# A change to a kernel

A Trainium2 kernel in Tile. Each change is traced through the code before it is run; then its result is given, and at the end why.

## The inputs

From the reference program:

~~~python
D_MODEL = 1024
BATCH = 1
SEQ = 256
DEPTH = 2
EPS = 1e-6
ROPE_THETA = 10000.0
D_FF = 2816
CONV_K = 4
BLOCK = 128
D_MIX = 2 * D_MODEL
SSD_WIDTH = D_MIX // 2
SSD_HEAD_DIM = 64
SSD_HEADS = SSD_WIDTH // SSD_HEAD_DIM
SSD_GROUPS = 2
SSD_STATE = 128
SSD_CONV_DIM = SSD_WIDTH + 2 * SSD_GROUPS * SSD_STATE
SSD_CHUNK = 128
ML_WIDTH = D_MIX - SSD_WIDTH
ML_HEADS = 4
ML_V_DIM = ML_WIDTH // ML_HEADS
ML_QK_DIM = ML_V_DIM // 2
ML_CHUNK = 128
HY_SPLITS = (SSD_WIDTH, SSD_CONV_DIM, SSD_HEADS, ML_HEADS * ML_QK_DIM, ML_HEADS * ML_QK_DIM,
             ML_WIDTH, ML_WIDTH, ML_HEADS, ML_HEADS)
HY_IN = sum(HY_SPLITS)
ATT_HEAD_DIM = 64
ATT_HEADS = D_MODEL // ATT_HEAD_DIM
IDX_HEADS = ATT_HEADS // 2
IDX_DIM = ATT_HEAD_DIM
TOPK_MAX = 256
SA_SPLITS = (ATT_HEADS * ATT_HEAD_DIM, ATT_HEAD_DIM, ATT_HEAD_DIM, IDX_HEADS * IDX_DIM, IDX_DIM, IDX_HEADS)
SA_IN = sum(SA_SPLITS)
N_EVEN = (DEPTH + 1) // 2
N_ODD = DEPTH // 2
GRID_W = 64
NA_HEADS = 8
NA_HEAD_DIM = 64
def setup_inputs(seed=0):
    out = dict(first_inputs(seed))
    for name, value in second_inputs(seed + 1).items():
        if name != "x":
            out[name + "_2"] = value
    return out
def setup_inputs(seed=0):
    import zlib
    import numpy as np
    out = dict(_drawn_inputs(seed))
    spreads = {}
    factors = {'hy_conv_b': 2.89,
     'hy_d_skip': 3.611,
     'hy_igate_bias': 64.0,
     'hy_mlstm_norm': 3.438,
     'sa_q_norm': 8.0,
     'sa_k_norm': 8.0,
     'na_q_norm_2': 8.0,
     'na_k_norm_2': 8.0,
     'na_rpb_2': 5.971,
     'gla_gf_up_2': 2.669,
     'gla_gf_bias_2': 22.546,
     'gla_gb_bias_2': 43.04,
     'gla_out_norm_2': 3.886,
     'mla_cq_norm_2': 8.0,
     'mla_ckv_norm_2': 8.0,
     'mla_q_norm_2': 8.0,
     'mla_k_norm_2': 8.0,
     'ffn2_norm_2': 2.696,
     'gla_gb_up_2': 8.0}
    for name, (base, spread) in spreads.items():
        noise = np.random.default_rng([zlib.crc32(name.encode()), seed]).standard_normal(out[name].shape)
        drawn = base * np.exp(spread * noise) if base else spread * noise
        out[name] = __import__('jax').numpy.asarray(drawn.astype(out[name].dtype))
    for name, factor in factors.items():
        out[name] = (out[name] * factor).astype(out[name].dtype)
    return out
~~~

## The kernel

This version passes the check below. Parts that the changes do not touch are left out, as marked.

~~~python
from contextlib import ExitStack, nullcontext
import concourse.bass as bass
from concourse import mybir
F32 = mybir.dt.float32
F32R = mybir.dt.float32r
BF16 = mybir.dt.bfloat16
I32 = mybir.dt.int32
U32 = mybir.dt.uint32
AF = mybir.ActivationFunctionType
OP = mybir.AluOpType
AX = mybir.AxisListType
D = 1024
DFF = 2816
NB = DFF // 256
EPS = 1e-6
BIG = 2.0 ** 100
TAKEN = -3.4e38
C_ID, C_TRIU, C_ONES, C_CAUS, C_MF, C_MB, C_COS, C_SIN, C_INV = (
    0, 128, 256, 384, 512, 640, 768, 896, 1024)
NCONST = 1056
INV_FREQ_HEX = (
    "0000803f11f93f3f9af50f3f9be8d73e9be8a13e24d4723e8718363e778d083e"
    "cdcccc3d0e94993dc355663d15ba2c3de286013d5043c23c39ad913cf17b5a3c"
    "0ad7233cb0b9f53b9c44b83b772e8a3b373e4f3b0d691b3b2815e93a8ec9ae3a"
    "6f12833a8c94443a166a133a2617dd395fcba53914a8783953773a3972d40b39")
class Dry:
    def __getattr__(self, name):
        return self
    def __call__(self, *a, **k):
# ... lines 30 to 35 stand in the diff
    NR, NHL, LOOK, NQ = 4, 5, 3, 5
    def __init__(self, nc, tc, A, out, stages, order, es):
        self.nc, self.tc, self.A, self.out, self.es = nc, tc, A, out, es
        self.dry = order is None
        self.order = order if order is not None else []
        self.index = {}
        if not self.dry:
            for j, u in enumerate(self.order):
                self.index[u] = j
        self.made, self.used = [], 0
        self.ring, self.hold = [], None
        self.stages = stages
        P = self.pool
        self.cst = P("cst", 1)
        self.rr = P("raw", self.NR)
        self.hh = P("hh", self.NHL)
        self.ll = P("ll", self.NHL)
        self.hq = P("hq", self.NQ)
        self.nrm = P("nrm", 1)
        self.sm = P("sm", 4)
        self.psp = P("psum", 1, 1)
        self.n = 0
    def pool(self, name, bufs, psum=None, es=None):
        kw = {"space": bass.MemoryType.PSUM} if psum else {}
        return (es or self.es).enter_context(
            self.tc.tile_pool(name=name, bufs=bufs, reuse_waits="tile", **kw))
    def t(self, pool, shape, tag, dt=F32, **kw):
        self.n += 1
        return pool.tile(list(shape), dt, name=f"{tag}_{self.n}", tag=tag, **kw)
    def small(self, shape, tag, dt=F32, **kw):
        return self.t(self.sm, shape, tag, dt, **kw)
    def pj(self):
        return self.t(self.psp, [128, 512], "pj", bufs=3)
    def pa(self):
        return self.t(self.psp, [128, 512], "pa", bufs=3)
    def pb(self):
        return self.t(self.psp, [128, 512], "pb", bufs=2)
    def four(self):
        return [[self.pj(), self.pj()], [self.pj(), self.pa()]]
    copy_pins, prep_pins, prep_pin = (), (), None
    loaded = None
    def pinned(self, pins, rest=None):
        return self.after(pins.pop(0) if pins else rest)
    def prep(self):
        nc = self.nc
        parts, kstep, w, slot, pool = self.order[len(self.made)]
# ... lines 82 to 85 left out
        for name, idx, k0, nk, c0, ncol in parts:
            src = self.A[name]
            for i in idx:
                src = src[i]
            src = src[k0 * 128:(k0 + nk) * 128, c0:c0 + ncol].rearrange("(k p) n -> p k n", p=128)
            with self.after(self.loaded):
                self.loaded = nc.sync.dma_start(rv[:, :, off:off + ncol], src)
            off += ncol
        if slot:
            h, l = (self.t(getattr(self, pool), [128, 1024], tag, F32R) for tag in slot)
        else:
            h, l = self.t(self.hh, [128, 1024], "wh", F32R), self.t(self.ll, [128, 1024], "wl", F32R)
        with self.pinned(() if slot else self.copy_pins):
            nc.scalar.activation(h[:, :n], r[:, :n], AF.Copy)
        name, _, k0, _, c0, _ = parts[0]
        eng = nc.gpsimd if self.on_pool(name, k0, c0) else nc.vector
        with self.pinned(() if slot else self.prep_pins, self.prep_pin):
            eng.tensor_tensor(l[:, :n], r[:, :n], h[:, :n].bitcast(F32), op=OP.subtract)
# ... lines 104 to 110 stand in the diff
            if u not in self.index:
                self.index[u] = len(self.order)
                self.order.append(u)
            return Dry(), Dry()
        self.used = max(self.used, self.index[u] + 1)
        self.ahead(self.index[u] + 1)
        return self.made[self.index[u]]
    def ahead(self, upto):
        while len(self.made) < min(len(self.order), upto + self.LOOK):
            n = len(self.made)
            if self.hold is not None and self.order[n][3] is None and sum(self.ring[self.hold:n]) >= self.NHL:
                assert n >= upto
                return
# ... lines 124 to 138 stand in the diff
        pv = p[:, :n * 128].rearrange("p (k n) -> p k n", k=n)
        hv, lv = quad[0][:, t, 0:n, :], quad[1][:, t, 0:n, :]
        act = nc.scalar.activation(hv, pv, AF.Copy)
        dve = nc.vector.tensor_tensor(lv, pv, hv.bitcast(F32), op=OP.subtract)
        return pe, act, dve
    def kt(self, quads, k, t=None):
        q = quads[k // 4]
        t = slice(0, 2) if t is None else t
        return q[0][:, t, k % 4, :], q[1][:, t, k % 4, :]
    def rstd(self, ss, n, inv_n, tag, eps=EPS):
        nc = self.nc
        m = self.small([128, n], tag + "m")
        nc.vector.tensor_scalar(m, ss, inv_n, eps, op0=OP.mult, op1=OP.add)
        r = self.small([128, n], tag + "r")
        nc.gpsimd.tensor_tensor(r, m, self.mhalf[:, :n], op=OP.pow)
        return r
    def row(self, pool, src, n, tag, **kw):
        r = self.t(pool, [128, n], tag, **kw)
        self.nc.sync.dma_start(r, src.unsqueeze(0).to_broadcast([128, n]))
        return r
    def load_gain(self, j, first=None, src0=None):
# ... lines 160 to 162 left out
        A = self.A
        k, i = s[0], int(s[1]) if s[1].isdigit() else 0
        if s == "hy":
            src = A["mix_norm"][0]
        elif s == "sa":
            src = A["mix_norm"][1]
        elif k == "f":
            src = A["ffn_norm"][i // 2][i % 2]
        elif k == "g":
            src = A["ffn1_norm_2" if i % 2 == 0 else "ffn2_norm_2"][i // 2]
        else:
            src = A["mix_norm_2"][i]
        self.gain = self.t(self.nrm, [128, D], "gain")
        n = D if first is None else D // 2
        for o in range(0, D, n):
            if first is not None:
                self.nc.sync.dma_start(first[:, o:o + n], src0[:, o:o + n])
            self.nc.sync.dma_start(self.gain[:, o:o + n], src[o:o + n].unsqueeze(0).to_broadcast([128, n]))
        self.hT = [self.quad(), self.quad()]
    def urgent(self):
        return self.tc.high_priority(offset=self.URGENT)
    def norm(self, t, late):
        nc = self.nc
        X = self.X[t]
        at = {"pe": [], "act": [], "dve": [], "xg": []}
        def factor():
            ss, m = self.small([128, 2], "ss"), self.small([128, 2], "nm")
            for j in range(2):
                s = slice(j * 512, j * 512 + 512)
                sq = self.t(self.nrm, [128, 512], "sq", BF16)
                at["sq"] = nc.scalar.activation(sq, X[:, s], AF.Square, accum_out=ss[:, j:j + 1])
                if j == 0:
                    nc.vector.tensor_scalar(m[:, 0:1], ss[:, 0:1], 1.0 / D, EPS, op0=OP.mult, op1=OP.add)
                else:
                    nc.vector.scalar_tensor_tensor(m[:, 1:2], ss[:, 1:2], 1.0 / D, m[:, 0:1], op0=OP.mult, op1=OP.add)
            r = self.small([128, 1], "nr")
            nc.gpsimd.tensor_tensor(r, m[:, 1:2], self.mhalf[:, :1], op=OP.pow)
            return r
        def rest(r):
            for j in range(2):
                s = slice(j * 512, j * 512 + 512)
                xg = self.t(self.nrm, [128, 512], "xg", bufs=2)
                if r is None:
                    g = nc.vector.tensor_tensor(xg, X[:, s], self.gain[:, s], op=OP.mult)
# ... lines 207 to 219 left out
    def after(self, pin):
        return self.tc.issue_after(pin.ins) if pin is not None and not self.dry else nullcontext()
    feed = ()
    def fed(self):
        pin, self.feed = (self.feed[0], self.feed[1:]) if self.feed else (None, ())
        return self.after(pin)
    def proj_nat(self, hT, nk, name, idx, cols, evac, first=False):
        w = sum(c[1] for c in cols)
        step = max(s for s in (1, 2, 4, 8) if s * w <= 1024 and nk % s == 0)
        p = [self.pj(), self.pj()]
        unit = lambda k0: self.unit(*[(name, idx, k0, step, c0, n) for c0, n in cols])
        def products(k0, u, t):
            for k in range(step):
                at = self.mm3(p[t][:, :w], self.kt(hT, k0 + k, t), (u[0][:, k, :], u[1][:, k, :]),
                              k0 + k == 0, k0 + k == nk - 1)
            return at
        if first:
            self.held()
            us = [(k0, unit(k0)) for k0 in range(0, nk, step)]
            at = None
            for t in range(2):
                with self.after(at):
                    for k0, u in us:
                        last = products(k0, u, t)
                at = last
                evac(t, p[t])
            self.hold = None
            return
        for k0 in range(0, nk, step):
            u = unit(k0)
            with self.fed():
                for t in range(2):
                    products(k0, u, t)
        for t in range(2):
            evac(t, p[t])
    def proj_chan(self, hT, nk, name, idx, cols, evac):
        w = sum(c[1] for c in cols)
        nf = (w + 127) // 128
        step = max(s for s in (1, 2, 4, 8) if s * w <= 1024 and nk % s == 0)
        p = [self.pj() for _ in range(nf)]
        for k0 in range(0, nk, step):
# ... lines 261 to 269 left out
    def out_proj(self, quads, name, idx, nk, finish, slots, scale=1.0):
        nc = self.nc
        p = self.four()
        us = {}
        late = nk - len(slots)
        def products(ts, js, ks):
            for k in ks:
                if k not in us:
                    us[k] = self.unit((name, idx, k, 1, 0, 1024), slot=slots[k - late] if k >= late else None)
                u = us[k]
                for t in ts:
                    for j in js:
                        s = slice(j * 512, j * 512 + 512)
                        at = self.mm3(p[t][j], self.kt(quads, k, t), (u[0][:, 0, s], u[1][:, 0, s]), k == 0, k == nk - 1)
            return at
        products((0, 1), (0, 1), range(0, late))
        half = late + len(slots) // 2
        self.close(p, lambda t, j, n: products((t,), (j,), (range(late, half), range(half, nk))[n]), scale, finish)
    def close(self, p, products, scale, finish, copied=None):
        look, self.LOOK = self.LOOK, 0
# ... lines 290 to 323 left out
        hT, rs = self.hT, dict(self.rs)
# ... lines 325 to 334 left out
                def products(k0, u, t):
                    for k in range(2):
                        at = self.mm3(q[t], self.kt(hT, k0 + k, t), (u[0][:, k, :], u[1][:, k, :]), k0 + k == 0, k0 + k == 7)
                    return at
# ... lines 339 to 383 left out
    def hybrid(self, finish):
        nc, A, hT = self.nc, self.A, self.hT
        es = ExitStack()
        pool = self.pool("hy", 1, es=es)
        T = lambda shape, tag, dt=F32, **kw: self.t(pool, shape, tag, dt, **kw)
        W = "hy_w_in"
        triu, ident, ones = self.c[:, C_TRIU:C_TRIU + 128], self.ident, self.c[:, C_ONES:C_ONES + 128]
        b24 = T([128, 24], "b24")
        for src, o, n in (("hy_dt_bias", 0, 16), ("hy_igate_bias", 16, 4), ("hy_fgate_bias", 20, 4)):
# ... lines 393 to 471 left out
        hv = lambda ap: ap.rearrange("p (h n) -> p h n", n=64)
# ... lines 473 to 525 left out
        qT, kT = T([128, 4, 256], "qT"), T([128, 4, 256], "kT")
# ... lines 527 to 536 left out
        hn = [T([128, 1024], f"hn{t}") for t in range(2)]
# ... lines 538 to 594 left out
        yq = {}
        def z_proj(g):
            yq[g] = self.quad()
            def evz(t, p):
# ... lines 599 to 604 left out
                jk = T([128, 512], "jk", BF16)
                nc.scalar.activation(jk, y, AF.Square, accum_out=zss[t][:, g:g + 1])
                rs = self.rstd(zss[t][:, g:g + 1], 1, 1.0 / 512, "z", 4 * EPS)
# ... lines 608 to 611 left out
        def o_proj(g):
            mq[g] = self.quad()
            mrow = self.row(pool, A["hy_mlstm_norm"][0][g * 512:g * 512 + 512], 512, "row", bufs=2)
            def evo(t, p):
# ... lines 616 to 619 left out
                rs = self.rstd(hss[t][:, 2 * g:2 * g + 2], 2, 4.0 / 256, "o", 4 * EPS)
# ... lines 621 to 643 left out
        self.phase = pool
        self.out_proj([yq[0], yq[1], mq[0], mq[1]], "hy_w_out", (0,), 16, finish, [("qT", "kT"), ("v0", "v1"), ("bct", "hin"), ("cin", "xs")])
        es.close()
    def attention(self, T, banks, scores, vals, dv, y, bank, obank, ahead, late):
        nc = self.nc
        hv = lambda ap: ap.rearrange("p (h n) -> p h n", n=dv)
        n = sum(2 for t, _ in banks if t == 0)
        acc, den, Es, at = {}, {}, {}, {}
        def first(k):
# ... lines 653 to 655 left out
            S, E = scores(t, hs)
            nm = self.small([128, 2], "snm")
# ... lines 658 to 661 left out
        def second(k):
            t, hs = banks[k]
            E = Es.pop(k).rearrange("p h n -> p (h n)")
            q = bank()
            for b in range(4):
                at["T", k] = nc.tensor.transpose(q[:, b * 128:b * 128 + 128], E[:, b * 128:b * 128 + 128], self.ident)
            PT = T([128, 4, 128], "sPT", bufs=2)
# ... lines 669 to 678 left out
                    at["V", k] = nc.tensor.matmul(acc[t][:, h * dv:h * dv + dv], PT[:, j * 2 + b, :], vals(b, h), start=b == 0, stop=b == 1)
        def close(t):
            rs = den[t][:, :n]
            nc.vector.reciprocal(rs, rs)
            on = T([128, 512], "sE", bufs=2)
            nc.vector.tensor_tensor(hv(on), hv(acc[t]), rs.unsqueeze(2).to_broadcast([128, n, dv]), op=OP.mult)
            self.to_T(on, t, y)
        for k in range(len(banks) + ahead + late):
# ... lines 687 to 689 left out
            if 0 <= k < len(banks):
                second(k)
            k -= late
            if k >= 0 and (k + 1 == len(banks) or banks[k + 1][0] != banks[k][0]):
                close(banks[k][0])
        return at
    alt = False
    def rope_tables(self):
        nc, A, ident = self.nc, self.A, self.ident
        es = ExitStack()
        pool = self.pool("rp", 1, es=es)
        T = lambda shape, tag, dt=F32: self.t(pool, shape, tag, dt)
        C = lambda shape, tag, dt=F32: self.t(self.sa_out, shape, tag, dt)
        maskid = C([128, 128], "mid", BF16)
        nc.vector.tensor_scalar(maskid, ident, -BIG, None, op0=OP.mult)
        cz, cm = C([128, 256], "cz"), C([128, 256], "cm")
        caus = self.c[:, C_CAUS:C_CAUS + 128]
        for r, f in ((cz, 1.0), (cm, 1.0 / BIG)):
# ... lines 708 to 710 left out
        nc.sync.dma_start(pos, A["positions"][0].rearrange("(t p) -> p t", p=128))
# ... lines 712 to 718 left out
        cs2, sn2 = C([128, 2, 64], "cs2"), C([128, 2, 64], "sn2")
        def sine(shift, out):
# ... lines 721 to 723 left out
            nc.vector.tensor_scalar(n, n, MAGIC, None, op0=OP.subtract)
            nc.vector.tensor_scalar(nh, n, 1.0 / 1024, MAGIC, op0=OP.mult, op1=OP.add)
            nc.vector.tensor_scalar(nh, nh, MAGIC, None, op0=OP.subtract)
            nc.vector.scalar_tensor_tensor(n, nh, -1024.0, n, op0=OP.mult, op1=OP.add)
            src = ang
            for k in (C1, C2, C3):
                nc.vector.scalar_tensor_tensor(y, nh, -1024.0 * k, src, op0=OP.mult, op1=OP.add)
                nc.vector.scalar_tensor_tensor(y, n, -k, y, op0=OP.mult, op1=OP.add)
                src = y
# ... lines 733 to 736 left out
        sine(0.25, cs2[:, :, 0:32])
        sine(0.0, sn2[:, :, 32:64])
        nc.vector.tensor_copy(cs2[:, :, 32:64], cs2[:, :, 0:32])
        nc.vector.tensor_scalar(sn2[:, :, 0:32], sn2[:, :, 32:64], -1.0, None, op0=OP.mult)
        def gained(name, scale, tag):
            g = self.row(pool, A[name][0], 64, "gn")
            a, b = C([128, 2, 64], tag + "a"), C([128, 2, 64], tag + "b")
            nc.vector.scalar_tensor_tensor(a, cs2, scale, g.unsqueeze(1).to_broadcast([128, 2, 64]), op0=OP.mult, op1=OP.mult)
            for o in (0, 32):
                nc.vector.scalar_tensor_tensor(b[:, :, o:o + 32], sn2[:, :, o:o + 32], scale,
                                               g[:, 32 - o:64 - o].unsqueeze(1).to_broadcast([128, 2, 32]),
                                               op0=OP.mult, op1=OP.mult)
            return a, b
        qa, qb = gained("sa_q_norm", 0.125, "qn")
        ka, kb = gained("sa_k_norm", 1.0, "kn")
        self.tables = maskid, cs2, sn2, qa, qb, ka, kb, cz, cm
        es.close()
    def sa_in(self, j):
        slot = (f"lh{j}", f"ll{j}") if j < 3 else None
        if j < 2:
# ... lines 757 to 766 stand in the diff
        ident = self.ident
# ... lines 768 to 773 stand in the diff
        qiT = T([128, 2, 4, 128], "qiT")
        v = T([128, 2, 64], "v")
        wi = T([128, 2, 8], "wi")
        qT = T([128, 2, 8, 128], "qT")
        def rope(out, x, a, b, H, copies=1, r=None):
            tmp = T([128, 512], "rt", bufs=2)[:, :H * 64]
# ... lines 780 to 952 stand in the diff
        es = ExitStack()
        pool = self.pool("m2", 1, es=es)
        T = lambda shape, tag, dt=F32, **kw: self.t(pool, shape, tag, dt, **kw)
        g2 = lambda: T([128, 512], "g2", bufs=3)
        ident = self.ident
        W = "w_in_2"
        hv = lambda ap, n=64: ap.rearrange("p (h n) -> p h n", n=n)
        col = lambda ap: ap.unsqueeze(1)
        nag = T([128, 2], "nag")
        for j, s in enumerate(("na_q_norm_2", "na_k_norm_2")):
            for b in range(2):
                nc.sync.dma_start(nag[b * 64:b * 64 + 64, j:j + 1], col(A[s][i]))
        nc.vector.tensor_scalar(nag[:, 0:1], nag[:, 0:1], 0.125, None, op0=OP.mult)
        crow = T([128, 512], "th", bufs=4)
        for j, s in enumerate(("mla_cq_norm_2", "mla_ckv_norm_2")):
            nc.sync.dma_start(crow[:, j * 256:j * 256 + 256], A[s][i].unsqueeze(0).to_broadcast([128, 256]))
        qrow = self.row(pool, A["mla_q_norm_2"][i], 192, "qrow")
        krow = self.row(pool, A["mla_k_norm_2"][i], 192, "krow")
        nc.vector.tensor_scalar(qrow, qrow, 192.0 ** -0.5, None, op0=OP.mult)
        grow = self.row(pool, A["gla_out_norm_2"][i], 128, "grow")
# ... lines 973 to 975 left out
        for d, s in enumerate(("gf", "gb")):
            nc.sync.dma_start(gup[64 + d * 16:80 + d * 16, d * 256:d * 256 + 256], A[f"gla_{s}_up_2"][i])
            nc.sync.dma_start(gb[:, d * 2:d * 2 + 2], A[f"gla_{s}_bias_2"][i].rearrange("(f p) -> p f", p=128))
        rst = T([128, 256], "rst")
        nc.gpsimd.memset(rst, 1.0)
        nc.gpsimd.memset(hv(rst)[:, :, 0:1], 0.0)
        naT = [T([128, 4, 256], "naq"), T([128, 4, 256], "nak")]
        nav = T([128, 2, 512], "nav")
        yna = self.quad()
        na_heads = [[0, 2], [1, 3], [4, 6], [5, 7]]
        def na_proj(j):
            if j == 2:
                self.proj_nat(hT, 8, W, (i,), [(1024, 512)], lambda t, p: nc.scalar.activation(nav[:, t, :], p, AF.Copy))
                return
            def ev_na(t, p):
                sq = g2()
                nc.scalar.activation(sq, p, AF.Square)
                ss = self.small([128, 8], "nss")
                nc.vector.tensor_reduce(ss, hv(sq), axis=AX.X, op=OP.add)
                r = self.rstd(ss, 8, 1.0 / 64, "na")
                x = g2()
                nc.vector.tensor_tensor(hv(x), hv(p), r.unsqueeze(2).to_broadcast([128, 8, 64]), op=OP.mult)
                q = self.pa()
                for k in range(4):
                    nc.tensor.transpose(q[:, k * 128:k * 128 + 128], x[:, k * 128:k * 128 + 128], ident)
                nc.scalar.activation(naT[j][:, :, t * 128:t * 128 + 128], hv(q, 128), AF.Copy, scale=nag[:, j:j + 1])
            self.proj_nat(hT, 8, W, (i,), [(j * 512, 512)], ev_na, first=j == 0)
        def na_scores(t, hs):
            bias = T([128, 512], "sE", bufs=2).rearrange("p (h n) -> p h n", h=2)
            s = na_heads.index(hs)
            nc.sync.dma_start(bias, A["na_bias"][i][t][:, 2 * s:2 * s + 2, :])
            q = self.pa()
            b = slice(hs[0] % 2 * 64, hs[0] % 2 * 64 + 64)
            for j, h in enumerate(hs):
                nc.tensor.matmul(q[:, j * 256:j * 256 + 256], naT[0][b, h // 2, t * 128:t * 128 + 128], naT[1][b, h // 2, :],
                                 start=True, stop=True)
            nc.vector.tensor_tensor(bias, hv(q, 256), bias, op=OP.add)
            return bias, bias
        def na_att():
            self.attention(T, [(t, hs) for t in range(2) for hs in na_heads], na_scores,
                           lambda b, h: nav[:, b, h * 64:h * 64 + 64], 64, yna, self.pa, self.pa, 0, 0)
# ... lines 1017 to 1019 left out
        def rope(out, x, t, H):
            tmp = T([128, 2, 64], "rt", bufs=2)[:, :H, :]
            cs = self.c[:, C_COS + t * 64:C_COS + t * 64 + 64]
            sn = self.c[:, C_SIN + t * 64:C_SIN + t * 64 + 64]
            for o in (0, 32):
                nc.gpsimd.tensor_tensor(tmp[:, :, o:o + 32], x[:, :, 32 - o:64 - o],
                                        col(sn[:, o:o + 32]).to_broadcast([128, H, 32]), op=OP.mult)
            nc.vector.tensor_tensor(out, x, col(cs).to_broadcast([128, H, 64]), op=OP.mult)
            nc.vector.tensor_tensor(out, out, tmp, op=OP.add)
        def ev_low(f, p):
# ... lines 1030 to 1033 left out
            for t in range(2):
                jk = T([128, 64], "jk1", BF16)
# ... lines 1036 to 1061 left out
        def ev_c(t, p):
            ss = self.small([128, 2], "css")
            jk = T([128, 256], "jk0", BF16)
# ... lines 1065 to 1195 left out
            def ev_kv(t, p):
                pv = hv(p, 256)
                nc.vector.tensor_copy(hv(mv[:, t, half * 256:half * 256 + 256], 128), pv[:, :, 128:256])
                jk = T([128, 192], "jk3", BF16)
                for j in range(2):
                    h = half * 2 + j
                    nc.scalar.activation(jk[:, :128], pv[:, j, 0:128], AF.Square, accum_out=mss[:, t, 1, h:h + 1])
                s2 = mss[:, t, 1, half * 2:half * 2 + 2]
                nc.vector.tensor_scalar(s2, s2, krs[:, t:t + 1], None, op0=OP.add)
                r = self.rstd(s2, 2, 1.0 / 192, "uk")
                x = g2()
                for j in range(2):
                    nc.vector.scalar_tensor_tensor(x[:, j * 128:j * 128 + 128], pv[:, j, 0:128], r[:, j:j + 1], krow[:, 0:128],
                                                   op0=OP.mult, op1=OP.mult)
                    nc.vector.tensor_scalar(x[:, 256 + j * 64:320 + j * 64], kro[:, t, :], r[:, j:j + 1], None, op0=OP.mult)
                put(t, half, lambda k: x[:, k * 128:k * 128 + 128], x[:, 256:384], mk)
# ... lines 1212 to 1273 left out
        self.phase = pool
# ... lines 1275 to 1277 left out
        nc, A = self.nc, self.A
        self.X = [self.t(self.cst, [128, D], f"X{t}") for t in range(2)]
        c = self.c = self.t(self.cst, [128, NCONST], "const")
        self.ident = c[:, C_ID:C_ID + 128]
        self.mhalf = self.t(self.cst, [128, 24], "mhalf")
        nc.gpsimd.memset(self.mhalf, -0.5)
        self.zero = self.t(self.cst, [128, 128], "zero")
# ... lines 1285 to 1291 left out
        with self.after(self.norm(1, self.stages[0][0] in "fg")["act"][1]):
# ... lines 1293 to 1295 left out
        self.rs = {}
        self.setup()
        def finish(t, j):
            if j + 1 < len(self.stages):
                if t == 0:
                    self.load_gain(j + 1)
                return self.norm(t, self.stages[j + 1][0] in "fg")
# ... lines 1303 to 1323 left out
def build(nc, tc, A, out, stages=STAGES):
# ... lines 1325 to 1366 left out
    c0 = np.clip(cc[:, None] - 8, 0, 48)
# ... lines 1368 to 1379 left out
    data = {k: np.ascontiguousarray(v) for k, v in inputs.items() if k not in _SKIP}
    data.update(constants(inputs))
    arrays, A = {}, {}
    for name, a in data.items():
        arrays[f"in_{name}"] = a
        A[name] = nc.dram_tensor(f"in_{name}", a.shape, mybir.dt.from_np(a.dtype), kind="ExternalInput").ap()
# ... lines 1386 to 1390 left out
~~~

## The check

Each version is built for the chip and then run in the instruction-level simulator with its race detector on. The run must end, and the outputs must be finite and agree with the reference within bounds. A version can fail by a data race, a semaphore race, a deadlock, NaN or inf, wrong values, a read of memory that it has not written, or a refusal by the build. The simulator fills memory that was never written with NaN and refuses most reads of bytes that still belong to an earlier tile. Tile gives a tile its slot at its first write; tiles of one tag take their slots in the order in which the code first writes them, while other ready work may be reordered; a deadlock over slots is found when the kernel is built. The race detector takes semaphore waits and drains, with what follows from them, as order. Queue order serves between TensorE's matmuls and transposes, except in the row-tile case below; on another engine it does not order a compute instruction's write after an earlier compute instruction's read, whatever the distance. It also counts as data races, when nothing orders them, two engines on one PSUM bank and 32-partition quadrant, reads included; two matmuls from different row tiles of one tiling mode into one bank and quadrant; and two Pool instructions in which different Q7 cores both read or both write the same 16 partitions, the cores being counted from each operand's start partition. A wait on an engine's compute instruction covers its earlier compute instructions. Most reads of SBUF or PSUM bytes last written under another tensor's name are refused, padding included.

## Change 1, to the kernel above

~~~diff
--- before.py
+++ after.py
@@ -30,6 +30,16 @@
         return self
     def __getitem__(self, key):
         return self
+class InOrder:
+    def __init__(self, kern, eng):
+        self.kern, self.eng, self.last = kern, eng, None
+    def __getattr__(self, name):
+        fn = getattr(self.eng, name)
+        def call(*a, **k):
+            with self.kern.after(self.last):
+                self.last = fn(*a, **k)
+            return self.last
+        return call
 STAGES = ["f0", "hy", "f1", "f2", "sa", "f3", "g0", "m0", "g1", "g2", "m1", "g3"]
 class Kern:
     URGENT = 400
@@ -104,7 +114,7 @@
         self.made.append((h[:, :n].rearrange("p (k n) -> p k n", n=w), l[:, :n].rearrange("p (k n) -> p k n", n=w)))
         self.ring.append(not slot)
     def on_pool(self, name, k0, c0):
-        return name == "sa_w_in" and c0 == 512 or name == "sa_w_out" and k0 in (3, 5, 6)
+        return name == "sa_w_in" and c0 in (0, 512) or name == "sa_w_out" and k0 < 2
     def unit(self, *parts, slot=None, pool="phase"):
         u = (tuple(parts), parts[0][3], sum(p[5] for p in parts), slot, pool)
         if self.dry:
@@ -124,15 +134,15 @@
             self.prep()
     def held(self):
         self.hold = self.used
-    def mm3(self, out, a, b, start, stop):
-        mm = self.nc.tensor.matmul
+    def mm3(self, out, a, b, start, stop, mm=None):
+        mm = mm or self.nc.tensor.matmul
         mm(out, a[0], b[0], start=start, stop=False)
         mm(out, a[0], b[1], start=False, stop=False)
         return mm(out, a[1], b[0], start=False, stop=stop)
     def quad(self):
         return (self.t(self.hq, [128, 2, 4, 128], "qh", F32R), self.t(self.hq, [128, 2, 4, 128], "ql", F32R))
-    def to_T(self, src, t, quad, n=4, bank=None):
-        nc = self.nc
+    def to_T(self, src, t, quad, n=4, bank=None, nc=None):
+        nc = nc or self.nc
         p = (bank or self.pa)()
         for k in range(n):
             pe = nc.tensor.transpose(p[:, k * 128:(k + 1) * 128], src[:, k * 128:(k + 1) * 128], self.ident)
@@ -757,10 +767,10 @@
             return self.unit(("sa_w_in", (0,), j * 4, 4, 1664, 72), ("sa_w_in", (0,), j * 4, 4, 1024, 128), slot=slot, pool="sa_out")
         return self.unit(("sa_w_in", (0,), j * 2 - 4, 2, 1152, 512), slot=slot, pool="sa_out")
     def sa_w_out(self, k):
-        slot = (f"lh{k}", f"ll{k}") if k < 3 else None
+        slot = (f"lh{k - 5}", f"ll{k - 5}") if k > 4 else None
         return self.unit(("sa_w_out", (0,), k, 1, 0, 1024), slot=slot, pool="sa_out")
     def sparse(self, finish):
-        nc, A, hT = self.nc, self.A, self.hT
+        A, hT = self.A, self.hT
         es = ExitStack()
         pool = self.pool("sa", 1, es=es)
         T = lambda shape, tag, dt=F32, **kw: self.t(pool, shape, tag, dt, **kw)
@@ -768,6 +778,10 @@
         maskid, cs2, sn2, qa, qb, ka, kb, cz, cm = self.tables
         hv = lambda ap: ap.rearrange("p (h n) -> p h n", n=64)
         at = {}
+        class nc:
+            tensor, vector = InOrder(self, self.nc.tensor), InOrder(self, self.nc.vector)
+            scalar, gpsimd = self.nc.scalar, self.nc.gpsimd
+        mm, V = nc.tensor.matmul, nc.vector
         kz = T([128, 2, 2, 256], "kz")
         nc.gpsimd.memset(kz[64:128, :, 0, :], 0.0)
         nc.gpsimd.memset(kz[0:64, :, 1, :], 0.0)
@@ -780,173 +794,286 @@
             half = lambda ap: ap.rearrange("p h (o n) -> p h o n", o=2)
             wide = lambda ap: ap.unsqueeze(1).to_broadcast([128, H, 64])
             if r is None:
-                nc.vector.tensor_tensor(half(hv(tmp)), half(hv(x))[:, :, ::-1, :], half(wide(b)), op=OP.mult)
-                nc.vector.tensor_tensor(hv(x), hv(x), wide(a), op=OP.mult)
+                V.tensor_tensor(half(hv(tmp)), half(hv(x))[:, :, ::-1, :], half(wide(b)), op=OP.mult)
+                V.tensor_tensor(hv(x), hv(x), wide(a), op=OP.mult)
             else:
-                nc.vector.scalar_tensor_tensor(half(hv(tmp)), half(hv(x))[:, :, ::-1, :], r, half(wide(b)), op0=OP.mult, op1=OP.mult)
-                nc.vector.scalar_tensor_tensor(hv(x), hv(x), r, wide(a), op0=OP.mult, op1=OP.mult)
+                V.scalar_tensor_tensor(half(hv(tmp)), half(hv(x))[:, :, ::-1, :], r, half(wide(b)), op0=OP.mult, op1=OP.mult)
+                V.scalar_tensor_tensor(hv(x), hv(x), r, wide(a), op0=OP.mult, op1=OP.mult)
             two = lambda ap: ap.unsqueeze(1).to_broadcast([128, copies, H * 64])
-            return nc.vector.tensor_tensor(out, two(x), two(tmp), op=OP.add)
-        def transp(dst, src, n, name):
-            q = self.pb()
+            return V.tensor_tensor(out, two(x), two(tmp), op=OP.add)
+        def transp(src, n, bank=None):
+            q = (bank or self.pb)()
             for k in range(n):
-                pe = nc.tensor.transpose(q[:, k * 128:k * 128 + 128], src[:, k * 128:k * 128 + 128], ident)
-            at[name] = pe
-            if dst is None:
-                return q
-            nc.scalar.activation(dst, q[:, :n * 128].rearrange("p (k n) -> p k n", k=n), AF.Copy)
-        def ev_kv(t, p):
-            ts = slice(t * 128, t * 128 + 128)
+                nc.tensor.transpose(q[:, k * 128:k * 128 + 128], src[:, k * 128:k * 128 + 128], ident)
+            return q
+        def products(p, us, step, w, t, ks):
+            for k in ks:
+                h, l = us[k // step]
+                self.mm3(p[:, :w], self.kt(hT, k, t), (h[:, k % step, :], l[:, k % step, :]), k == 0, k == 7, mm)
+        def kv_norm(t, p):
             jk = T([128, 64], "jkk")
             ss = self.small([128, 1], "kss")
-            nc.scalar.activation(jk, p[:, 72:136], AF.Square, accum_out=ss)
-            r = self.rstd(ss, 1, 1.0 / 64, "k")
-            o = T([128, 2, 128], "ko", bufs=2)
-            ov = o.rearrange("p i (d n) -> p i d n", d=2)
-            for i in range(2):
-                if i == 0:
-                    rope(ov[:, 0], p[:, 0:64], cs2[:, t, :], sn2[:, t, :], 1, 2)
-                    nc.scalar.activation(wi[:, t, :], p[:, 64:72], AF.Copy, scale=8.0 ** -0.5 * 64.0 ** -0.5)
-                    nc.scalar.activation(v[:, t, :], p[:, 136:200], AF.Copy)
-                else:
-                    rope(ov[:, 1], p[:, 72:136], ka[:, t, :], kb[:, t, :], 1, 2, r)
-                q = transp(None, o[:, i, :], 1, ("k", i, t))
-                for d in range(2):
-                    b = slice(d * 64, d * 64 + 64)
-                    nc.scalar.activation(kz[b, i, d, ts], q[b, 0:128], AF.Copy)
-        def ev_qi(t, p):
-            o = T([128, 512], "qo", bufs=2)
-            rope(o.unsqueeze(1), p, cs2[:, t, :], sn2[:, t, :], 8)
-            transp(qiT[:, t], o, 4, ("i", t))
-            if t == 1:
-                nc.scalar.activation(self.small([128, 1], "ex"), self.zero[:, 0:1], AF.Exp)
-        def first_proj():
-            self.held()
-            us = [self.sa_in(j) for j in range(6)]
-            pin = None
-            for t in range(2):
-                for n, (mine, step, w, ev) in enumerate(((us[:2], 4, 200, ev_kv), (us[2:], 2, 512, ev_qi))):
-                    p = self.pj()
-                    with self.after(pin):
-                        for k in range(8):
-                            h, l = mine[k // step]
-                            last = self.mm3(p[:, :w], self.kt(hT, k, t), (h[:, k % step, :], l[:, k % step, :]), k == 0, k == 7)
-                    pin = last
-                    with self.urgent():
-                        ev(t, p)
-            self.hold = None
+            sq = nc.scalar.activation(jk, p[:, 72:136], AF.Square, accum_out=ss)
+            if t == 0:
+                with self.after(sq):
+                    nc.scalar.activation(self.small([128, 1], "ex"), self.zero[:, 0:1], AF.Exp)
+            m = self.small([128, 1], "km")
+            r = self.small([128, 1], "kr")
+            self.nc.vector.tensor_scalar(m, ss, 1.0 / 64, EPS, op0=OP.mult, op1=OP.add)
+            at["kr", t] = nc.gpsimd.tensor_tensor(r, m, self.mhalf[:, :1], op=OP.pow)
+            nc.scalar.activation(wi[:, t, :], p[:, 64:72], AF.Copy, scale=8.0 ** -0.5 * 64.0 ** -0.5)
+            nc.scalar.activation(v[:, t, :], p[:, 136:200], AF.Copy)
+            return r
+        def key(t, i, p, r):
+            o = T([128, 128], f"ko{i}", bufs=2)
+            ov = o.rearrange("p (d n) -> p d n", d=2)
+            if i == 0:
+                rope(ov, p[:, 0:64], cs2[:, t, :], sn2[:, t, :], 1, 2)
+            else:
+                rope(ov, p[:, 72:136], ka[:, t, :], kb[:, t, :], 1, 2, r)
+            return o
+        def key_T(t, i, o):
+            q = transp(o, 1, self.pa)
+            for d in range(2):
+                b = slice(d * 64, d * 64 + 64)
+                nc.scalar.activation(kz[b, i, d, t * 128:t * 128 + 128], q[b, 0:128], AF.Copy)
+        def wide(t, p, a, b):
+            o = T([128, 512], "qo", bufs=3)
+            rope(o.unsqueeze(1), p, a[:, t, :], b[:, t, :], 8)
+            return o
+        def wide_T(dst, o, bank=None):
+            q = transp(o, 4, bank)
+            nc.scalar.activation(dst, q.rearrange("p (k n) -> p k n", k=4), AF.Copy)
         mb = [T([128, 128 * (t + 1)], f"mb{t}", BF16) for t in range(2)]
-        def select(t):
+        sc = [T([128, 128 * (t + 1)], f"sc{t}") for t in range(2)]
+        def index_scores(t):
             nk = 128 * (t + 1)
             hn = 4 // (t + 1)
-            sc = T([128, nk], f"sc{t}")
+            qs = []
             for h0 in range(0, 8, hn):
-                q = self.pa()
+                q = (self.pa if h0 < 6 else self.pb)()
                 for j in range(0, hn, 2):
-                    at["x", t, h0] = nc.tensor.matmul(q[:, j * nk:j * nk + 2 * nk].rearrange("p (d n) -> p d n", d=2),
-                                                      qiT[:, t, (h0 + j) // 2, :], kz[:, 0, :, 0:nk], start=True, stop=True)
+                    mm(q[:, j * nk:j * nk + 2 * nk].rearrange("p (d n) -> p d n", d=2),
+                       qiT[:, t, (h0 + j) // 2, :], kz[:, 0, :, 0:nk], start=True, stop=True)
                 nc.scalar.activation(q, q, AF.Relu)
-                for j in range(hn):
-                    nc.vector.scalar_tensor_tensor(sc, q[:, j * nk:j * nk + nk], wi[:, t, h0 + j:h0 + j + 1],
-                                                   cz[:, 256 - nk:] if h0 + j == 0 else sc, op0=OP.mult, op1=OP.add)
-            for _ in range(8):
+                qs.append(q)
+            return qs
+        def weigh(t, qs):
+            nk = 128 * (t + 1)
+            hn = 4 // (t + 1)
+            for h in range(8):
+                V.scalar_tensor_tensor(sc[t], qs[h // hn][:, h % hn * nk:h % hn * nk + nk], wi[:, t, h:h + 1],
+                                       cz[:, 256 - nk:] if h == 0 else sc[t], op0=OP.mult, op1=OP.add)
+        def top(t, rounds):
+            for n in rounds:
                 m8 = self.small([128, 8], "m8")
-                nc.vector.max(m8, sc)
-                nc.vector.match_replace(sc, m8, sc, TAKEN)
-            at["mb", t] = nc.vector.scalar_tensor_tensor(mb[t], sc, -3.2e38, cm[:, 256 - nk:], op0=OP.is_gt, op1=OP.subtract)
+                V.max(m8, sc[t])
+                V.match_replace(sc[t], m8, sc[t], TAKEN)
+            if n == 7:
+                at["mb", t] = V.scalar_tensor_tensor(mb[t], sc[t], -3.2e38, cm[:, 256 - 128 * (t + 1):], op0=OP.is_gt, op1=OP.subtract)
         qr = {}
-        def proj_q(j):
-            def ev_q(t, p):
-                sq = T([128, 512], "on")
-                nc.scalar.activation(sq, p, AF.Square)
-                o = T([128, 512], "qo", bufs=2)
-                rope(o.unsqueeze(1), p, qa[:, t, :], qb[:, t, :], 8)
-                transp(qT[:, t, 4 * j:4 * j + 4], o, 4, ("q", t, j))
-                ss = self.small([128, 8], "qss")
-                nc.vector.tensor_reduce(ss, hv(sq), axis=AX.X, op=OP.add)
-                m = self.small([128, 8], "qm")
-                nc.vector.tensor_scalar(m, ss, 1.0 / 64, EPS, op0=OP.mult, op1=OP.add)
-                qr[t, j] = T([128, 8], f"qr{t}{j}")
-                nc.gpsimd.tensor_tensor(qr[t, j], m, self.mhalf[:, :8], op=OP.pow)
-            self.proj_nat(hT, 8, "sa_w_in", (0,), [(j * 512, 512)], ev_q)
+        def q_square(t, p):
+            sq = T([128, 512], "on", bufs=2)
+            nc.scalar.activation(sq, p, AF.Square)
+            return sq
+        def q_norm(t, j, sq):
+            ss = self.small([128, 8], "qss")
+            V.tensor_reduce(ss, hv(sq), axis=AX.X, op=OP.add)
+            m = self.small([128, 8], "qm")
+            V.tensor_scalar(m, ss, 1.0 / 64, EPS, op0=OP.mult, op1=OP.add)
+            qr[t, j] = T([128, 8], f"qr{t}{j}")
+            nc.gpsimd.tensor_tensor(qr[t, j], m, self.mhalf[:, :8], op=OP.pow)
+        def q_units(j):
+            self.held()
+            us = [self.unit(("sa_w_in", (0,), k, 2, j * 512, 512)) for k in range(0, 8, 2)]
+            self.hold = None
+            return us
         yq = [self.quad(), self.quad()]
         acc, den = {}, {}
-        def scores(t, g, h0):
+        banks = [(t, g, h0) for t, g in ((0, 0), (0, 1), (1, 0), (1, 1)) for h0 in range(0, 8, 4 // (t + 1))]
+        Ss, Es, PTs = {}, {}, {}
+        def scores(i):
+            t, g, h0 = banks[i]
             nk = 128 * (t + 1)
             hn = 4 // (t + 1)
+            S = Ss[i] = self.pa()
+            Sv = S.rearrange("p (j n) -> p j n", j=hn)
+            mm(Sv, maskid, mb[t].unsqueeze(1).to_broadcast([128, hn, nk]), start=True, stop=False)
+            for j in range(0, hn, 2):
+                mm(Sv[:, j:j + 2, :], qT[:, t, g * 4 + (h0 + j) // 2, :], kz[:, 1, :, 0:nk], start=False, stop=j + 2 == hn)
+        def exps(i):
+            t, g, h0 = banks[i]
+            nk = 128 * (t + 1)
+            hn = 4 // (t + 1)
+            Sv = Ss[i].rearrange("p (j n) -> p j n", j=hn)
             if h0 == 0:
                 den[t, g] = T([128, 8], "rs", bufs=2)
             r = qr[t, g]
-            S = self.pa()
-            Sv = S.rearrange("p (j n) -> p j n", j=hn)
-            nc.tensor.matmul(Sv, maskid, mb[t].unsqueeze(1).to_broadcast([128, hn, nk]), start=True, stop=False)
-            for j in range(0, hn, 2):
-                nc.tensor.matmul(Sv[:, j:j + 2, :], qT[:, t, g * 4 + (h0 + j) // 2, :], kz[:, 1, :, 0:nk], start=False, stop=j + 2 == hn)
-            nm = self.small([128, hn], "snm")
-            nc.vector.tensor_reduce(nm, Sv, axis=AX.X, op=OP.max, negate=True)
-            nc.vector.tensor_tensor(nm, nm, r[:, h0:h0 + hn], op=OP.mult)
-            E = T([128, 512], "sE", bufs=3)
+            nm = self.small([128, hn], "snm", bufs=4)
+            V.tensor_reduce(nm, Sv, axis=AX.X, op=OP.max, negate=True)
+            at["nm", i] = V.tensor_tensor(nm, nm, r[:, h0:h0 + hn], op=OP.mult)
+            E = Es[i] = T([128, 512], "sE", bufs=3)
             for j in range(hn):
                 nc.scalar.activation(E[:, j * nk:j * nk + nk], Sv[:, j, :], AF.Exp, bias=nm[:, j:j + 1], scale=r[:, h0 + j:h0 + j + 1],
                                      accum_out=den[t, g][:, h0 + j:h0 + j + 1])
-            return E
-        def values(t, g, h0, E):
-            q = self.pj()
+        def turn(i):
+            q, E = Ss.pop(i), Es.pop(i)
             for b in range(4):
-                at["T", t, g, h0] = nc.tensor.transpose(q[:, b * 128:b * 128 + 128], E[:, b * 128:b * 128 + 128], ident)
-            PT = T([128, 4, 128], "sPT", bufs=2)
-            self.alt = not self.alt
-            if self.alt:
+                nc.tensor.transpose(q[:, b * 128:b * 128 + 128], E[:, b * 128:b * 128 + 128], ident)
+            PT = PTs[i] = T([128, 4, 128], "sPT", bufs=2)
+            if i % 2:
+                V.tensor_copy(PT, q.rearrange("p (b n) -> p b n", b=4))
+            else:
                 nc.scalar.activation(PT, q.rearrange("p (b n) -> p b n", b=4), AF.Copy)
-            else:
-                nc.vector.tensor_copy(PT, q.rearrange("p (b n) -> p b n", b=4))
+        def values(i):
+            t, g, h0 = banks[i]
+            PT = PTs.pop(i)
             if h0 == 0:
                 acc[t, g] = self.pb()
             for n in range(4):
                 h, b = h0 + n // (t + 1), n % (t + 1)
-                nc.tensor.matmul(acc[t, g][:, h * 64:h * 64 + 64], PT[:, n, :], v[:, b, :], start=b == 0, stop=b == t)
+                mm(acc[t, g][:, h * 64:h * 64 + 64], PT[:, n, :], v[:, b, :], start=b == 0, stop=b == t)
         def close(t, g):
-            on = T([128, 512], "on")
+            on = T([128, 512], "on", bufs=2)
             rs = den[t, g]
-            nc.vector.reciprocal(rs, rs)
-            nc.vector.tensor_tensor(hv(on), hv(acc[t, g]), rs.unsqueeze(2).to_broadcast([128, 8, 64]), op=OP.mult)
-            self.to_T(on, t, yq[g])
-        first_proj()
+            V.reciprocal(rs, rs)
+            V.tensor_tensor(hv(on), hv(acc[t, g]), rs.unsqueeze(2).to_broadcast([128, 8, 64]), op=OP.mult)
+            return on
+        po = {}
+        def out_part(t, ks, js=(0, 1)):
+            for k in ks:
+                u = self.sa_w_out(k)
+                for j in js:
+                    s = slice(j * 512, j * 512 + 512)
+                    last = self.mm3(po[t][j], self.kt(yq, k, t), (u[0][:, 0, s], u[1][:, 0, s]), k == 0, k == 7, mm)
+            return last
+        def residual(t, j):
+            s = slice(j * 512, j * 512 + 512)
+            with self.urgent():
+                self.nc.vector.tensor_tensor(self.X[t][:, s], po[t][j], self.X[t][:, s], op=OP.add)
+        self.prep_pins = []
+        look, self.LOOK = self.LOOK, 0
+        self.held()
+        us = [self.sa_in(j) for j in range(6)]
         with self.urgent():
-            select(0)
-            select(1)
-        proj_q(0)
+            p0, r = self.pj(), {}
+            products(p0, us[:2], 4, 200, 0, range(8))
+            r[0] = kv_norm(0, p0)
+            i0 = self.pj()
+            products(i0, us[2:], 2, 512, 0, range(8))
+            key_T(0, 0, key(0, 0, p0, None))
+            p1 = self.pj()
+            products(p1, us[:2], 4, 200, 1, range(8))
+            r[1] = kv_norm(1, p1)
+            wide_T(qiT[:, 0], wide(0, i0, cs2, sn2))
+            o = key(0, 1, p0, r[0])
+            i1 = self.pj()
+            products(i1, us[2:], 2, 512, 1, range(0, 2))
+            o2 = key(1, 0, p1, None)
+            qs = index_scores(0)
+            products(i1, us[2:], 2, 512, 1, range(2, 4))
+            key_T(1, 0, o2)
+            products(i1, us[2:], 2, 512, 1, range(4, 8))
+            weigh(0, qs)
+        self.hold = None
+        self.LOOK = look
+        self.prep_pin = at["kr", 0]
+        us = q_units(0)
+        with self.urgent():
+            q00 = self.pj()
+            products(q00, us, 2, 512, 0, range(0, 4))
+            wide_T(qiT[:, 1], wide(1, i1, cs2, sn2))
+            o2 = key(1, 1, p1, r[1])
+            top(0, range(8))
+            products(q00, us, 2, 512, 0, range(4, 6))
+            qs = index_scores(1)
+            products(q00, us, 2, 512, 0, range(6, 8))
+            s00 = q_square(0, q00)
+            weigh(1, qs)
+            q01 = self.pj()
+            products(q01, us, 2, 512, 1, range(0, 5))
+            wide_T(qT[:, 0, 0:4], wide(0, q00, qa, qb))
+            q_norm(0, 0, s00)
+            key_T(0, 1, o)
+            key_T(1, 1, o2)
+            products(q01, us, 2, 512, 1, range(5, 8))
+            s01 = q_square(1, q01)
+            top(1, range(0, 3))
+            o01 = wide(1, q01, qa, qb)
+            q_norm(1, 0, s01)
+        us = q_units(1)
+        with self.urgent():
+            q10 = self.pj()
+            products(q10, us, 2, 512, 0, range(0, 6))
+            wide_T(qT[:, 1, 0:4], o01)
+            products(q10, us, 2, 512, 0, range(6, 8))
+            s10 = q_square(0, q10)
+            top(1, range(3, 6))
+            scores(0)
+            exps(0)
+            scores(1)
+            o10 = wide(0, q10, qa, qb)
+            q_norm(0, 1, s10)
+            exps(1)
+            q11 = self.pj()
+            products(q11, us, 2, 512, 1, range(0, 5))
+            wide_T(qT[:, 0, 4:8], o10)
+            products(q11, us, 2, 512, 1, range(5, 8))
+            s11 = q_square(1, q11)
+            top(1, range(6, 8))
+            o11 = wide(1, q11, qa, qb)
+            q_norm(1, 1, s11)
+        self.phase = pool
         self.prep_pin = at["mb", 1]
-        self.phase = pool
-        proj_q(1)
-        banks = [(t, g, h0) for t, g in ((0, 0), (0, 1), (1, 0), (1, 1)) for h0 in range(0, 8, 4 // (t + 1))]
-        Es = {}
-        AHEAD, LATE = 2, 2
-        for i in range(len(banks) + AHEAD + LATE):
-            if i < len(banks):
-                Es[i] = scores(*banks[i])
-            n = i - AHEAD
-            if 0 <= n < len(banks):
-                values(*banks[n], Es.pop(n))
-            n -= LATE
-            if n >= 0 and banks[n:n + 1] and banks[n][:2] not in [x[:2] for x in banks[n + 1:]]:
-                close(*banks[n][:2])
-        OPINS = {(0, k): 4 + k for k in range(8)}
-        for t in range(2):
-            p = [self.pj(), self.pj()]
-            for k in range(8):
-                u = self.sa_w_out(k)
-                pin = OPINS.get((t, k))
-                with self.after(at["T", *banks[pin]] if pin else None):
-                    for j in range(2):
-                        s = slice(j * 512, j * 512 + 512)
-                        self.mm3(p[j], self.kt(yq, k, t), (u[0][:, 0, s], u[1][:, 0, s]), k == 0, k == 7)
-            with self.urgent():
-                for j in range(2):
-                    s = slice(j * 512, j * 512 + 512)
-                    nc.vector.tensor_tensor(self.X[t][:, s], p[j], self.X[t][:, s], op=OP.add)
-            finish(t)
+        ons = {}
+        n = len(banks)
+        ending = {max(i for i in range(n) if banks[i][:2] == x): x for x in ((0, 0), (0, 1), (1, 0), (1, 1))}
+        for i in range(2, n + 4):
+            if i == 4:
+                wide_T(qT[:, 1, 4:8], o11)
+            if i - 2 < n:
+                turn(i - 2)
+            if i == 7:
+                po[0] = [self.pj(), self.pj()]
+            if 7 <= i < 15:
+                out_part(0, [i - 7])
+            if 0 <= i - 3 < n:
+                values(i - 3)
+            if i - 4 in ending:
+                x = ending[i - 4]
+                on = close(*x)
+                if x == (1, 1):
+                    residual(0, 0)
+                    residual(0, 1)
+                    at0 = finish(0)
+                    po[1] = [self.pj(), self.pa()]
+                    out_part(1, range(0, 3))
+                    self.to_T(on, x[0], yq[x[1]], bank=self.pb, nc=nc)
+                else:
+                    ons[i + 1] = on, x
+            if i in ons:
+                on, x = ons.pop(i)
+                self.to_T(on, x[0], yq[x[1]], bank=self.pj if x[0] == 0 else self.pb, nc=nc)
+            if i < n:
+                scores(i)
+                exps(i)
+                if i < 8:
+                    self.prep_pins = [at["nm", i]]
+                    self.LOOK = 0
+                    self.ahead(len(self.made) + 1)
+                    self.LOOK = look
+        last = out_part(1, [3, 4])
         self.prep_pin = None
+        if at0:
+            self.copy_pins = [None, None, at0["act"][0]]
+            self.prep_pins = [at0["xg"][1], at0["xg"][1], at0["dve"][1]]
+        self.ahead(self.used)
+        for j in range(2):
+            out_part(1, (5, 6, 7), (j,))
+            residual(1, j)
+        at1 = finish(1)
+        self.copy_pins = []
+        self.prep_pins = [at1["xg"][1], at1["dve"][1]] if at1 else []
         es.close()
     def mixer2(self, i, finish):
         nc, A, hT = self.nc, self.A, self.hT
~~~

### Trace

1. Hunks in order.
- `InOrder` wraps an engine so that each call is traced under `after(self.last)`.
- `on_pool` moves `sa_w_in` columns 0 and 512 and `sa_w_out` k 0 and 1 to Pool.
- `mm3` and `to_T` take an optional issuer.
- `sa_w_out` puts k 5..7 in tags `lh0..lh2`/`ll0..ll2`; k 0..4 use the `wh`/`wl` ring (5 slots).
- `sparse` shadows `nc` with wrapped tensor and vector engines. `ko` becomes `ko0`/`ko1`, `qo` has 3 buffers, `on` has 2.
- The straight-line schedule replaces `first_proj`, `select` and `proj_q`; the bank loop is restaged over `pj` (3), `pa` (3) and `pb` (2), with output projection inside it.
- Prep pins and `ahead` calls are reset along the way.

2. Can `InOrder` itself make a cycle? Its edges run from a later traced instruction to an earlier one on one engine, so they follow code order. True data dependencies also follow code order. Only slot releases can point backward: a tile whose first write is traced before the last reader of the tile it replaces. Each tag therefore needs that check.

3. `pj`, three banks. The sequence is p0, i0, p1, i1, q00, q01, q10, q11, T00 (i=6), po[0] twice (i=7), T01 (i=8), po[1][0] (i=15).
- p0's last reader is `o = key(0, 1, p0, r[0])`, traced just before `i1 = self.pj()`.
- i0 is read by `wide(0, i0, ...)` earlier. p1 is last read by `key(1, 1, p1, r[1])`, before `top(0, ...)`. q11 needs q00; i1 and q00 are both consumed earlier.
- T00 needs q01, and po[0] needs q10 and q11 (`o11` precedes the loop). T01 needs T00, whose copies are traced at i=6. po[1][0] takes T01's bank.
All releases lie earlier.

4. `pa`. key_T(0,0), the two t=0 index banks and key_T(1,0) come first. Then `h0 < 6` gives three `pa` banks and one `pb` for t=1. They reuse the t=0 banks only after `weigh(0, qs)`, traced earlier. In the loop, `turn(i - 2)` precedes `scores(i)`, and `turn` transposes into the same S bank. S0 and S1 are live when i=2 takes the third; at i=3 S0 is free once its PT copy is done. po[1][1] comes after the last `turn` at i=13, and its release is `residual(1, 1)`, needing only its own products. This closes.

5. `pb`, two banks. acc(0,0) starts at i=3 in `values(0)`; o11's transpose takes the other at i=4; acc(0,1) starts at i=5 in `values(2)`. If it had to take acc(0,0)'s slot, `close(0, 0)` is traced after it in that same iteration. Does close wait for `values(2)`? It needs `values(1)` from i=4 and the vector copy of turn(3), whose transposes precede `values(2)` on TensorE. There is no cycle either way. acc(1,0) at i=7 has acc(0,0)'s bank, acc(1,1) at i=11 has acc(0,1)'s (closed i=7), and T(1,0) at i=12 follows the close at i=11.

6. `den`, tag "rs", bufs=2, is the one genuine backward release. den(1,0) is first written by the Exp of `exps(4)` at i=4, while den(0,0) is last read by `close(0, 0)` at i=5. The vector chain from exps(4) to that close holds the nm operations of bank 4 and turn(3)'s copy (odd, so vector). Those need scores(4) and E(3), not Exp(4). Close therefore runs while Exp(4) waits. den(1,1) at i=8 finds den(0,1) closed at i=7.

7. Other SBUF rings. E(i) reuses E(i-3), transposed at iteration i-1. PT(i-2) reuses PT(i-4), consumed by `values(i-4)` one iteration earlier. The fourth `qo` (o01) reuses i0's, transposed already; o11 reuses q00's. `on` alternates s00, s01, s10, s11, on00, on01, with each predecessor reduced or transposed before.

8. Weight ring. The order is sa 0..5, q0 6..9, q1 10..13, out0..7 14..21. `q_units(0)` holds at 6: unit 10 is the fifth, unit 11 stops with `n >= upto` true. `q_units(1)` likewise stops at 15. The loop preps 15..20 one by one for i=2..7. At i=11, k=4 makes 21; i=12..14 make 22..24, the next stage. If those use the ring, they need out0..2, released by `out_part(1, range(0, 3))`, traced later. Those products need po[1], yq and their own weights, nothing from 22..24. The waiting subtracts use `self.nc.vector`, outside the chain. So no cycle. `self.ahead(self.used)` is 22+3=25 and adds nothing; the pins set before it are replaced after `finish(1)`.

9. Is every operand written before its read? index_scores(0) reads kz[:,0,:,0:128], filled by key_T(0,0) and the memsets; index_scores(1) follows key_T(1,0). scores(0) needs kz index 1 from `key_T(0, 1, o)`, where `o` is still key(0,1), since only `o2` is rebound. It needs mb[0], written when `top(0, range(8))` reaches n=7. mb[1] is written by `top(1, range(6, 8))`. qT[:,1,4:8] comes at i=4; its first reader is scores(8). Banks 4..7 use qT[:,1,0:4] from `o01`.

10. Output projection. k=0..3 for t=0 at i=7..10 read yq[0], transposed at i=6; k=4..7 at i=11..14 read yq[1], transposed at i=8. For t=1, k=0..3 follow T(1,0) at i=12, and k=4 follows the last `to_T`. `(5, 6, 7), (j,)` completes each bank before its residual. Start is only k=0 and stop only k=7, each po half having its own bank. The PSUM page's `first_mm` hazard of the Trainium skill therefore does not arise.

11. In-place rotation: `q_square` reads q00 before `wide` overwrites it, and `kv_norm` squares columns 72:136 before `key(t, 1, ...)` does. Both are tracked through the tile. `weigh` indexes h//4 for t=0 (banks 0,1) and h//2 for t=1 (0..3), matching lists of two and four.

12. Legality: Pool subtracts read raw and h in SBUF, full 128 partitions; `pow` reads m from SBUF, so the Trainium skill's rule that GpSimd cannot touch PSUM (PSUM page) holds. The inner `wide` lambda in `rope` is local. `class nc` reads `self` from the enclosing function. SBUF grows by about 4 KiB (`qo`, `on`); the total cannot be formed.

13. In the dry pass the loop's `self.ahead(len(self.made) + 1)` reaches `prep` with stand-ins. Its visible calls work on those; lines 82 to 85 are left out, so nothing is concluded from them.

14. Weighing: no ordering, slot or value fault was found. The riskiest access is the Exp of bank 4 writing den(1,0) before `close(0, 0)` is traced; `V.reciprocal(rs, rs)`, with the multiply after it, closes it because that close depends only on bank 3 and earlier results plus bank 4's nm. Remaining doubt lies in unseen space and prep lines. The forecast is a pass.

Verdict before the run: it passes the check (chance of passing: 77 in 100).

### Result

The version passed the check.

## Why change 1 passed

A near version read memory that it had not written, or went out of bounds:

~~~text
RuntimeError: Attempt to read data for sbuf tensor qh_1500_7066 (id: 1248) accessed memory that's potentially conflicting with
  - qh_763_3750 (line 74, 
~~~

From that version to this one:

~~~diff
--- before.py
+++ after.py
@@ -1034,8 +1034,8 @@
             if i - 2 < n:
                 turn(i - 2)
-            if i == 6:
+            if i == 7:
                 po[0] = [self.pj(), self.pj()]
-            if 6 <= i < 14:
-                out_part(0, [i - 6])
+            if 7 <= i < 15:
+                out_part(0, [i - 7])
             if 0 <= i - 3 < n:
                 values(i - 3)
@@ -1054,5 +1054,5 @@
             if i in ons:
                 on, x = ons.pop(i)
-                self.to_T(on, x[0], yq[x[1]], bank=self.pj if x == (0, 0) else self.pb, nc=nc)
+                self.to_T(on, x[0], yq[x[1]], bank=self.pj if x[0] == 0 else self.pb, nc=nc)
             if i < n:
                 scores(i)
~~~

The place most easily broken is the first output product. `out_part(0, [i - 7])` reads `yq` for t=0, and `yq[0]` gets that half only from the `to_T` under `if i in ons`, which stands later in the loop body. `ending` maps bank 1 to (0, 0), so `close` runs at i=5 and `ons[i + 1]` schedules the transposes for i=6. With `if 7 <= i < 15`, k=0 is traced at i=7, after that write. k=4 comes at i=11, after the transposes of (0, 1) at i=8.

The near version traced `out_part(0, [i - 6])` from i=6. In that trip the k=0 products stand ahead of the `to_T`, so they read a quad that no traced instruction had yet written. Tile derives dependencies from traced order, so nothing made them wait. The message names a read of `qh_1500_7066` in bytes that may belong to the older `qh_763_3750`. That fits the high half of `yq[0]`; the message does not say which quad it is, so this is likely. The rule comes from the code's order and from the check's refusal of bytes still holding another tile.

On a chip. No chip run of this version is shown, and a pass in the simulator leaves that open.

The trace in hindsight. Step 10 decided it: it places the k=0 read at i=7 after the transposes at i=6, and k=4 at i=11 after i=8. Both recount correctly.

Step 1 is false in "moves `sa_w_in` columns 0 and 512": the old `on_pool` already had `c0 == 512`, so only column 0 moves.

Step 6 calls `den` "the one genuine backward release", which step 8 contradicts: units 22 to 24, if they use the ring, are prepared at i=12..14 but need out0..2, whose last readers are traced at i=15.

Step 14 ranks the Exp into den(1,0) as riskiest; its argument holds, but the near run points to the `yq` read. The pass settles the space and dry-pass doubts left open in steps 12 to 14, which rested on unseen lines.

To carry over. When a software-pipelined loop shifts the trip in which a tile is consumed, compute the trip of its first read and of its write, and if they are equal, compare their places in the loop body.
